# A change to a kernel

A Trainium2 kernel in raw Bass. Each change is traced through the code before it is run; then its result is given, and at the end why.

## The inputs

From the reference program:

~~~python
D_MODEL = 1024
BATCH = 1
SEQ = 1024
DEPTH = 1
D_MIX = D_MODEL
D_SSM = D_MIX // 2
SSM_GROUP = 16
N_SSM_GROUPS = D_SSM // SSM_GROUP
SSM_STATE = 64
N_DIR = 2
DT_MIN = 1e-3
DT_MAX = 1e-1
N_HEADS = 8
QK_NOPE_DIM = 64
QK_ROPE_DIM = 32
V_HEAD_DIM = 64
D_ATTN = N_HEADS * V_HEAD_DIM
Q_LORA_RANK = 256
KV_LORA_RANK = 128
ROPE_THETA = 10000.0
Q_BLOCK = 128
D_IN = D_SSM + Q_LORA_RANK + KV_LORA_RANK + QK_ROPE_DIM
N_EXPERTS = 64
TOP_K = 6
N_EXPERT_GROUPS = 8
TOPK_GROUPS = 4
D_EXPERT = 256
N_SHARED = 1
ROUTED_SCALE = 2.5
EXPERT_BLOCK = 128
DEEPNORM_ALPHA = (2 * DEPTH) ** 0.25
DEEPNORM_BETA = (8 * DEPTH) ** -0.25
LN_EPS = 1e-5
RMS_EPS = 1e-6
kernel_name = "hybrid_s5_mla_moe_deepnorm_encoder"
~~~

The reference program's inputs, by name, type and shape:

~~~text
x: float32 [1, 1024, 1024]
w_in: float32 [1, 1024, 928]
lam_re: float32 [1, 2, 32, 64]
lam_im: float32 [1, 2, 32, 64]
log_dt: float32 [1, 2, 32]
b_re: float32 [1, 2, 32, 64, 16]
b_im: float32 [1, 2, 32, 64, 16]
c_re: float32 [1, 2, 32, 16, 64]
c_im: float32 [1, 2, 32, 16, 64]
d_skip: float32 [1, 512]
w_glu: float32 [1, 512, 512]
b_glu: float32 [1, 512]
q_norm_g: float32 [1, 256]
w_uq: float32 [1, 256, 768]
kv_norm_g: float32 [1, 128]
w_ukv: float32 [1, 128, 1024]
w_o: float32 [1, 1024, 1024]
ln1_g: float32 [1, 1024]
ln1_b: float32 [1, 1024]
w_router: float32 [1, 1024, 64]
router_bias: float32 [1, 64]
we_gate: float32 [1, 64, 1024, 256]
we_up: float32 [1, 64, 1024, 256]
we_down: float32 [1, 64, 256, 1024]
ws_gate: float32 [1, 1024, 256]
ws_up: float32 [1, 1024, 256]
ws_down: float32 [1, 256, 1024]
ln2_g: float32 [1, 1024]
ln2_b: float32 [1, 1024]
~~~

## The kernel

This version passes the check below. Parts that the changes do not touch are left out, as marked.

~~~python
import math
from contextlib import ExitStack
import concourse.bass as bass
from concourse import mybir
f32 = mybir.dt.float32
i32 = mybir.dt.int32
u32 = mybir.dt.uint32
ALU = mybir.AluOpType
ACT = mybir.ActivationFunctionType
AX = mybir.AxisListType
P = 128
D = 1024
SEQ = 1024
T = 8
NC = SEQ // T
KD = D // P
D_SSM = 512
G = 32
CH = 16
N = 64
# ... lines 21 to 52 left out
    def sb(name, shape, dt):
        return ctx.enter_context(nc.sbuf_tensor(f"{stage}_{name}", shape, dt, side=side))
# ... lines 55 to 79 left out
    def link(self, ins):
        self.n += 1
        ins.then_inc(self.sem, 1)
        self.eng.wait_ge(self.sem, self.base + self.n)
C_ID, C_TRI, C_ONE, C_CHUNK, C_CHUNKR, C_COS, C_SIN, C_E, C_E128, C_TOK, C_PART, C_SGN, C_QUAD, C_END = [
    0, 128, 256, 384, 512, 640, 768, 896, 960, 1024, 1032, 1033, 1036, 1037]
def constants():
# ... lines 87 to 104 left out
    c[:, C_SGN] = np.where(p < N, 1.0, -1.0)
# ... lines 106 to 108 left out
def persistent(nc, ctx, k):
    sb, _, _ = makers(nc, ctx, "all")
# ... lines 111 to 120 left out
    k.chunk = const[:, C_CHUNK:C_CHUNK + NC]
    k.chunkr = const[:, C_CHUNKR:C_CHUNKR + NC]
    k.sgn = const[:, C_SGN:C_SGN + 1]
    k.sgn2pi = const[:, C_SGN + 1:C_SGN + 2]
    k.half_pi = const[:, C_SGN + 2:C_SGN + 3]
    k.part = const[:, C_PART:C_PART + 1]
# ... lines 127 to 129 left out
    k.cos_t, k.sin_t = [[k.x[:, at - 2 * u, :].rearrange("p (g n) -> p g n", n=NC) for u in range(2)] for at in (6, 7)]
# ... lines 131 to 141 left out
def phases(nc, dve, k, ch, b, u, d, turns, rounded):
    w = [P, 4, NC]
    fr = k.sin_t[u][:, d * 4:(d + 1) * 4, :]
    ch.link(nc.vector.tensor_tensor(fr, turns.unsqueeze(2).to_broadcast(w), (k.chunk, k.chunkr)[d].unsqueeze(1).to_broadcast(w), ALU.mult))
    ch.link(nc.vector.tensor_scalar(rounded, fr, ROUND, -ROUND, ALU.add, ALU.add))
    nc.vector.tensor_tensor(fr, fr, rounded, ALU.subtract).then_inc(k.ph_done, 1)
    dve.wait_ge(k.ph_done, b * 2 + d + 1)
def absolute_phases(nc, act, k, b, u):
    act.wait_ge(k.ph_done, b * 2 + 2)
    nc.scalar.activation(k.cos_t[u], k.sin_t[u], ACT.Abs).then_inc(k.abs_done, 1)
def turn_phases(nc, act, k, b, u):
    act.wait_ge(k.abs_done, b + 1)
    nc.scalar.activation(k.sin_t[u], k.sin_t[u], ACT.Sin, scale=k.sgn2pi)
    nc.scalar.activation(k.cos_t[u], k.cos_t[u], ACT.Sin, scale=-6.2831850, bias=k.half_pi).then_inc(k.tab_done, 1)
def load_heads(eng, k, h, u):
    eng.dma_start(k.wq[:, u], k.w_uq[0].rearrange("(k p) n -> p k n", p=P)[:, :, bass.ds(h * DQ, DQ)]).then_inc(k.head_in[u], 16)
    eng.dma_start(k.wkv[:, u, :], k.w_ukv[0][:, bass.ds(h * (NOPE + DV), NOPE + DV)]).then_inc(k.head_in[u], 16)
def project(nc, k, block):
    DG = 2 * G
    C1, C2 = 6.28125, TWO_PI - 6.28125
    PI = 3.1415925
    NCV = Q_RANK + KV_RANK + ROPE
    with ExitStack() as ctx:
        sb, ps, sem = makers(nc, ctx, "proj", k.held)
# ... lines 166 to 172 left out
        rms = sb("rms", [P, 2, T], f32)
        gq = sb("gq", [P, 2], f32)
        gkv = sb("gkv", [P, 1], f32)
        p_x = ps("p_x", [P, 2, KD, P])
        p_c = ps("p_c", [P, 2, 512])
        p_u = ps("p_u", [P, 2, 512])
        const_in, w_in, wu_in, g_in = sem("const_in"), sem("w_in"), sem("wu_in"), sem("g_in")
        k.u_out = sem("u_out")
        k.head_in = [sem(f"head_in{u}") for u in range(2)]
        x_in = [sem(f"x_in{t}") for t in range(T)]
        x_turned, xT_dve, xT_act = sem("x_turned"), sem("xT_dve"), sem("xT_act")
        c_done, c_read, sq_done, ms_done, rms_done = sem("c_done"), sem("c_read"), sem("sq_done"), sem("ms_done"), sem("rms_done")
        u_done, u_read, scaled, c_turned, cT_read, own = sem("u_done"), sem("u_read"), sem("scaled"), sem("c_turned"), sem("cT_read"), sem("own")
        lr = sb("lr", [DG, P], f32)
        li = sb("li", [DG, P], f32)
        dt = sb("dt", [DG, 2], f32)
        mag = sb("mag", [DG, P], f32)
        th = sb("th", [DG, P], f32)
        turns = sb("turns", [DG, P], f32)
        tmp = sb("tmp", [DG, 2, P], f32)
        cs = sb("cs", [DG, 2, P], f32)
        par = sb("par", [DG, 6, P], f32)
        ar, ai, kr, ki, t8, m8 = [par[:, i, :] for i in range(6)]
        prm = sb("prm", [P, 6, DG], f32)
# ... lines 197 to 203 stand in the diff
        p_p = p_x[:, 0, 0:4, :].rearrange("p k t -> p (k t)")
        lam_in, b_in, cm_in = sem("lam_in"), sem("b_in"), sem("cm_in")
        dt_done, lr_done, mag_done, ang_done, cs_done, par_done = sem("dt_done"), sem("lr_done"), sem("mag_done"), sem("ang_done"), sem("cs_done"), sem("par_done")
        par_turned, prm_kept, cm_turned = sem("par_turned"), sem("prm_kept"), sem("cm_turned")
        k.ph_done, k.abs_done, k.tab_done = sem("ph_done"), sem("abs_done"), sem("tab_done")
        k.u_read, k.c_turned, k.cT_read = u_read, c_turned, cT_read
        @block.sync
        def _(sp):
            sp.dma_start(k.const[:, :], k.consts).then_inc(const_in, 16)
            xv = k.x_in[0].rearrange("(c j) d -> c j d", j=T)
            wv = k.w_in[0].rearrange("(p k) n -> p k n", k=KD)
            for t in range(T):
                sp.dma_start(k.x[:, t, :], xv[:, t, :]).then_inc(x_in[t], 16)
                if t == 0:
                    sp.dma_start(w[:, :, D_SSM:], wv[:, :, D_SSM:]).then_inc(w_in, 16)
            sp.dma_start(w[:, :, 0:D_SSM], wv[:, :, 0:D_SSM]).then_inc(wu_in, 16)
            for kk in range(2):
                sp.dma_start(gq[:, kk:kk + 1], k.q_norm_g[0, kk * P:(kk + 1) * P].rearrange("(p o) -> p o", o=1)).then_inc(g_in, 16)
            sp.dma_start(gkv[:, :], k.kv_norm_g[0].rearrange("(p o) -> p o", o=1)).then_inc(g_in, 16)
            for half in range(2):
                cols = slice(half * N, (half + 1) * N)
                sp.dma_start(lr[:, cols], k.lam_re[0].rearrange("d g n -> (d g) n")).then_inc(lam_in, 16)
                sp.dma_start(li[:, cols], k.lam_im[0].rearrange("d g n -> (d g) n")).then_inc(lam_in, 16)
            sp.dma_start(dt[:, 0:1], k.log_dt[0].rearrange("d (g o) -> (d g) o", o=1)).then_inc(lam_in, 16)
            for half in range(2):
                rows, other = slice(half * N, (half + 1) * N), slice((1 - half) * N, (2 - half) * N)
                src = (k.b_re, k.b_im)[half][0].rearrange("d g n p -> n (d g) p")
                sp.dma_start(b1[rows, :, :], src).then_inc(b_in, 16)
                sp.dma_start(b2[other, :, :], src).then_inc(b_in, 16)
            for i, src in enumerate((k.c_re, k.c_im, k.c_re)):
                sp.dma_start(c_rows[:, :, i * N:(i + 1) * N],
                             src[0].rearrange("d g p n -> (d g p) n").rearrange("(a r) n -> r a n", r=P)).then_inc(cm_in, 16)
# ... lines 236 to 241 left out
        def _(pe):
# ... lines 243 to 252 left out
            def turn_c(t):
                pe.wait_ge(scaled, t + 1)
                if t >= 2:
                    pe.wait_ge(cT_read, t - 1)
# ... lines 257 to 276 left out
            for n in range(8):
# ... lines 278 to 283 left out
                if n == 4:
                    pe.wait_ge(cm_in, 48)
                    pe.wait_ge(prm_kept, 1)
                    for order in range(2):
                        for a in range(8):
                            last = nc.tensor.transpose(p_x[:, order, a, :], c_rows[:, a, order * N:order * N + P], k.ident)
# ... lines 290 to 302 left out
        def _(act):
            for t in range(T):
                act.wait_ge(x_turned, 2 * t + 2)
                nc.scalar.activation(xT[:, 4:8, t * P:(t + 1) * P], p_x[:, t % 2, 4:8, :], ACT.Copy).then_inc(xT_act, 1)
# ... lines 307 to 323 left out
            for n in range(8):
                m, half = n // 2, n % 2
                act.wait_ge(u_done, n + 1)
                nc.scalar.activation(uT[:, m, half * 512:(half + 1) * 512], p_u[:, n % 2, :], ACT.Copy).then_inc(u_read, 1)
# ... lines 328 to 332 left out
        def _(dve):
            ch = Chain(dve, own)
            tt, ts_, stt = nc.vector.tensor_tensor, nc.vector.tensor_scalar, nc.vector.scalar_tensor_tensor
# ... lines 336 to 345 left out
            ts_(lr[:, :], lr[:, :], -1e-4, None, ALU.min).then_inc(lr_done, 1)
            dve.wait_ge(dt_done, 1)
            dve.wait_ge(lr_done, 1)
            ch.link(ts_(th[:, :], li[:, :], dt[:, 1:2], None, ALU.mult))
            ch.link(ts_(turns[:, :], th[:, :], 1.0 / TWO_PI, ROUND, ALU.mult, ALU.add))
            ch.link(ts_(turns[:, :], turns[:, :], -ROUND, None, ALU.add))
            ch.link(stt(th[:, :], turns[:, :], -C1, th[:, :], ALU.mult, ALU.add))
            ch.link(stt(th[:, :], turns[:, :], -C2, th[:, :], ALU.mult, ALU.add))
            ch.link(ts_(th[:, :], th[:, :], PI, -PI, ALU.min, ALU.max))
            nc.vector.tensor_copy(tmp[:, 0, :], th[:, :])
            ch.link(stt(tmp[:, 1, :], th[:, :], -1.0, th[:, :], ALU.mult, ALU.max))
            ts_(tmp[:, 1, :], tmp[:, 1, :], -1.0, math.pi / 2, ALU.mult, ALU.add).then_inc(ang_done, 1)
# ... lines 358 to 360 left out
            c1, c2 = c[:, :, NCV - 32:NCV - 16], c[:, :, NCV - 16:NCV]
            dve.wait_ge(c_read, T)
            nc.vector.tensor_tensor(rot[:, 0], c1, k.cos, ALU.mult)
            nc.vector.tensor_tensor(rot[:, 1], c2, k.sin, ALU.mult)
            nc.vector.tensor_tensor(rot[:, 2], c1, k.sin, ALU.mult)
            ch.link(nc.vector.tensor_tensor(rot[:, 3], c2, k.cos, ALU.mult))
            nc.vector.tensor_tensor(c1, rot[:, 0], rot[:, 1], ALU.subtract)
            ch.link(nc.vector.tensor_tensor(c2, rot[:, 2], rot[:, 3], ALU.add))
# ... lines 369 to 382 left out
            ts_(cs[:, 0, :], ar, -1.0, None, ALU.add)
# ... lines 384 to 388 left out
            ch.link(tt(ki, tmp[:, 0, :], tmp[:, 1, :], ALU.subtract))
            tt(kr, kr, turns[:, :], ALU.mult)
            tt(ki, ki, turns[:, :], ALU.mult)
            ch.link(ts_(th[:, :], th[:, :], T / TWO_PI, None, ALU.mult))
            ch.link(ts_(cs[:, 1, :], th[:, :], ROUND, -ROUND, ALU.add, ALU.add))
            tt(t8, th[:, :], cs[:, 1, :], ALU.subtract)
# ... lines 395 to 403 left out
            wide = [P, DG, CH]
            krb, kib = prm[:, 2, :].unsqueeze(2).to_broadcast(wide), prm[:, 3, :].unsqueeze(2).to_broadcast(wide)
            ch.link(ts_(b2[:, :, :], b2[:, :, :], k.sgn, -1.0, ALU.mult, ALU.mult))
            tt(ba[:, :, :], b1[:, :, :], krb, ALU.mult)
            ch.link(tt(bb[:, :, :], b2[:, :, :], kib, ALU.mult))
            ch.link(tt(k.b1[:, :, :], ba[:, :, :], bb[:, :, :], ALU.add))
            tt(ba[:, :, :], b2[:, :, :], krb, ALU.mult)
            ch.link(tt(bb[:, :, :], b1[:, :, :], kib, ALU.mult))
            ch.link(tt(k.b2[:, :, :], ba[:, :, :], bb[:, :, :], ALU.subtract))
            nc.vector.memset(k.pw[:, 0, :, 0:1], 1.0)
            nc.vector.memset(k.pw[:, 1, :, 0:1], 0.0)
            nc.vector.tensor_copy(k.pw[:, 0, :, 1], prm[:, 0, :])
            ch.link(nc.vector.tensor_copy(k.pw[:, 1, :, 1], prm[:, 1, :]))
            for m in (1, 2, 4):
                w = [P, DG, m]
                re, im = k.pw[:, 0, :, 1:1 + m], k.pw[:, 1, :, 1:1 + m]
                sr, si = k.pw[:, 0, :, m:m + 1].to_broadcast(w), k.pw[:, 1, :, m:m + 1].to_broadcast(w)
                tt(pt[:, 0, :, 0:m], re, sr, ALU.mult)
                tt(pt[:, 1, :, 0:m], im, si, ALU.mult)
                tt(pt[:, 2, :, 0:m], re, si, ALU.mult)
                ch.link(tt(pt[:, 3, :, 0:m], im, sr, ALU.mult))
                tt(k.pw[:, 0, :, 1 + m:1 + 2 * m], pt[:, 0, :, 0:m], pt[:, 1, :, 0:m], ALU.subtract)
                ch.link(tt(k.pw[:, 1, :, 1 + m:1 + 2 * m], pt[:, 2, :, 0:m], pt[:, 3, :, 0:m], ALU.add))
            for i in range(2):
                ch.link(nc.vector.tensor_copy(k.pb[:, i, :, :], k.pw[:, i, :, ::-1]))
# ... lines 429 to 438 stand in the diff
                dve.wait_ge(c_turned, t + 1)
                nc.vector.tensor_scalar(k.cqT[:, 0, cols], p_c[:, t % 2, 0:P], gq[:, 0:1], None, ALU.mult)
                nc.vector.tensor_scalar(k.cqT[:, 1, cols], p_c[:, t % 2, P:2 * P], gq[:, 1:2], None, ALU.mult)
                nc.vector.tensor_scalar(k.ckvT[:, cols], p_c[:, t % 2, 2 * P:3 * P], gkv[:, 0:1], None, ALU.mult)
                for u in range(2):
                    last = nc.vector.tensor_copy(k.kT[NOPE:DQ, u, cols], p_c[NOPE:DQ, t % 2, 3 * P:4 * P])
                last.then_inc(cT_read, 1)
                if t in (3, 5):
                    b = (t - 3) // 2
                    for d in range(2):
                        at = d * G + b * 4
                        phases(nc, dve, k, ch, b, b, d, prm[:, 4, at:at + 4], k.x[:, 0, 0:4 * NC].rearrange("p (g n) -> p g n", g=4))
def gelu_cube(nc, k, m):
    return nc.vector.scalar_tensor_tensor(k.glu_a[m], k.glu_a[m], 1.0 / CUBE, k.glu_s[m], ALU.add, ALU.mult)
def gelu_sigmoid(nc, k, m):
    return nc.scalar.activation(k.glu_a[m], k.glu_a[m], ACT.Sigmoid, scale=GELU * CUBE)
def gelu_product(nc, k, m):
    return nc.vector.tensor_tensor(k.glu_s[m], k.glu_s[m], k.glu_a[m], ALU.mult)
def attend_and_scan(nc, k, block):
    SCALE = DQ ** -0.5
    GB = 4
    NG = 2 * GB
    S = T + 1
    with ExitStack() as ctx:
        sb, ps, sem = makers(nc, ctx, "att", k.held)
        wq, wkv, w_in = k.wq, k.wkv, k.head_in
        q = sb("q", [P, T, DQ], f32)
        qT = sb("qT", [DQ, 2, SEQ], f32)
        v = sb("v", [P, 2, T, DV], f32)
        nmax = sb("nmax", [P, 2], f32)
        total = sb("total", [P, 4], f32)
        rtotal = sb("rtotal", [P, 2], f32)
        pr = sb("pr", [P, SEQ], f32)
        prT = sb("prT", [P, T, P], f32)
        U = k.ring_a[:, :].rearrange("p (g n) -> p g n", g=G)
        ta = sb("ta", [P, GB, S, CH], f32)
        tb = sb("tb", [P, GB, S, CH], f32)
# ... lines 476 to 483 stand in the diff
        kt = sb("kt", [P, GB, T * CH], f32)
        gr = sb("gr", [P, GB, NC], f32)
# ... lines 486 to 492 stand in the diff
        p_s = ps("p_s", [P, SEQ])
        p_t = ps("p_t", [P, T, P])
        p_o = ps("p_o", [P, 512])
        p_p = ps("p_p", [P, 512])
        p_v = ps("p_v", [P, 2, GB, NC])
        banks = [p_t[:, 4 * half:4 * half + 4, :].rearrange("p k t -> p (k t)") for half in range(2)]
        quarters = p_p[:, :].rearrange("p (r n) -> p r n", r=GB)
        kT = k.kT
        part_done, part_kept, q_rotated = sem("part_done"), sem("part_kept"), sem("q_rotated")
        scored, topped, probs, p_turned, pT_kept = sem("scored"), sem("topped"), sem("probs"), sem("p_turned"), sem("pT_kept")
        o_done, o_read, own = sem("o_done"), sem("o_read"), sem("own")
        u_in, y_out, kt_in = sem("u_in"), sem("y_out"), sem("kt_in")
        vs_done, vs_turned, vsT_kept, ed_done = sem("vs_done"), sem("vs_turned"), sem("vsT_kept"), sem("ed_done")
        k_done, k_kept, ka_done = sem("k_done"), sem("k_kept"), sem("ka_done")
        v_done, v_read, g_done, y_done, y_kept, own_s = sem("v_done"), sem("v_read"), sem("g_done"), sem("y_done"), sem("y_kept"), sem("own_s")
        skip_done, cubed, squared, s_sig, yu_in = sem("skip_done"), sem("cubed"), sem("squared"), sem("s_sig"), [sem(f"yu_in{m}") for m in range(4)]
        w_glu_in, skip_in = sem("w_glu_in"), sem("skip_in")
        PARTS = ("q", "q", "k", "k", "qT", "qT", "v")
        NP = len(PARTS)
# ... lines 512 to 519 stand in the diff
            def batch(b):
                sp.wait_ge(ka_done, b + 1)
                for j in range(T):
                    sp.dma_start(kt[j * CH:(j + 1) * CH, :, :],
                                 ka[:, :, T - 1 - j:2 * T - 1 - j, :].rearrange("c g l d -> c g (l d)")).then_inc(kt_in, 16)
                sp.wait_ge(y_kept, b + 1)
                for j in range(T):
                    sp.dma_start(yv[j][:, bass.ds(b * GB, GB), :], ysb[j * CH:(j + 1) * CH, :, :]).then_inc(y_out, 16)
            sp.sem_inc(y_out, 1)
            uv = k.u_d.rearrange("(g c) (j n) -> j c g n", c=CH, j=T)
            yv = k.ys_d.rearrange("(g c) (j n) -> j c g n", c=CH, j=T)
            sp.wait_ge(k.u_out, 16 * 4)
            sp.wait_ge(k.u_read, 8)
            sp.wait_ge(k.c_turned, T)
            sp.wait_ge(k.cT_read, T)
            for first, end in ((0, 2 * GB), (2 * GB, G)):
                for j in range(T):
                    sp.dma_start(U[j * CH:(j + 1) * CH, first:end, :], uv[j][:, first:end, :]).then_inc(u_in, 16)
            with sp.Fori(0, HEADS // 2 - 1) as hh:
                for u in range(2):
                    h = hh * 2 + u
                    sp.wait_ge(part_done, h * NP + NP)
                    load_heads(sp, k, h + 2, u)
                    batch(h)
            for m in range(4):
# ... lines 545 to 552 left out
            sp.wait_ge(g_done, 2 * (HEADS - 1))
            for m in range(2):
                sp.dma_start(k.glu_s[m], k.ys_d[m * P:(m + 1) * P, :]).then_inc(yu_in[m], 16)
            sp.wait_ge(g_done, 2 * HEADS)
# ... lines 557 to 563 left out
        def _(pe):
# ... lines 565 to 571 left out
            def part(h, u, i, p_p=p_p):
# ... lines 573 to 578 left out
                                                    wq[:, u, kk, :], start=(kk == 0), stop=(kk == 1))
                elif what == "k":
                    last = nc.tensor.matmul(p_p[0:NOPE, :], wkv[:, u, 0:NOPE], k.ckvT[:, second * 512:(second + 1) * 512],
                                            start=True, stop=True)
                elif what == "v":
                    for t in range(T):
                        last = nc.tensor.matmul(p_p[:, t * DV:(t + 1) * DV], k.ckvT[:, t * P:(t + 1) * P], wkv[:, u, NOPE:],
                                                start=True, stop=True)
                else:
                    if second == 0:
                        pe.wait_ge(q_rotated, h + 1)
                    for r in range(4):
                        last = nc.tensor.transpose(p_p[0:DQ, r * P:(r + 1) * P], q[:, second * 4 + r, :], k.ident)
                last.then_inc(part_done, 1)
            def turn_vs(b, d):
                pe.wait_ge(vs_done, b * 2 + d + 1)
                for r in range(GB):
                    last = nc.tensor.transpose(quarters[:, r, :], vs[:, d * GB + r].rearrange("p j c -> p (j c)"), k.ident)
                last.then_inc(vs_turned, 1)
            def kernels(b, d):
                pe.wait_ge(ed_done, b * 2 + 2 - d)
                for r in range(GB):
                    last = nc.tensor.matmul(quarters[0:CH, r, :], bs[:, d * GB + r, :],
                                            ed1[:, d * GB + r, d:d + T, :].rearrange("p j c -> p (j c)"), start=True, stop=True)
                last.then_inc(k_done, 1)
# ... lines 604 to 613 stand in the diff
                pe.wait_ge(g_done, b * 2 + 2)
                for r in range(GB):
                    out = quarters[:, r, :]
# ... lines 617 to 625 stand in the diff
                h = hh * 2 + u
                kept = h * NP + NP
                for t in range(T):
                    n = h * T + t
                    pe.wait_ge(probs, n + 1)
                    if t + 1 < T:
                        scores(h, u, t + 1)
                    elif following:
                        scores(h + 1, 1 - u, 0)
                    if t == 3:
                        if following:
                            pe.wait_ge(part_kept, kept + 3)
                        else:
                            pe.wait_ge(k_kept, h * 2 + 2)
                        outputs(h)
                    for half in range(2):
                        for r in range(4):
                            j = half * 4 + r
                            last = nc.tensor.transpose(p_t[:, j, :], pr[:, j * P:(j + 1) * P], k.ident)
                        last.then_inc(p_turned, 1)
                    if following and t < NP:
                        if t == 0:
                            pe.wait_ge(w_in[1 - u], (hh + u) * 32 + 32)
                            pe.wait_ge(part_kept, kept)
# ... lines 650 to 654 left out
                        elif t == 6:
                            pe.wait_ge(vsT_kept, h * 2 + 3)
                        else:
                            pe.wait_ge(part_kept, kept + t)
                        part(h + 1, 1 - u, t)
                    if t == 1:
                        effects(h, 1)
                    if t == 7 and following:
# ... lines 663 to 670 left out
                    if t == 0:
                        if following:
# ... lines 673 to 676 left out
                    if following and t in (5, 6):
                        pe.wait_ge(part_kept, kept + t + 1)
                        turn_vs(h + 1, t - 5)
                    if following and t == 7:
                        pe.wait_ge(vsT_kept, h * 2 + 4)
# ... lines 682 to 684 left out
            for j, i in enumerate(FIRST_ORDER):
                pe.wait_ge(k.cT_read, 4 if j < 2 else T)
                if j >= 2:
                    pe.wait_ge(part_kept, j - 1)
                part(0, 0, i, banks[j % 2])
            pe.wait_ge(k.cT_read, T)
# ... lines 691 to 693 left out
            pe.wait_ge(vsT_kept, 1)
# ... lines 695 to 697 left out
            pe.wait_ge(vsT_kept, 2)
            kernels(0, 1)
            with pe.Fori(0, HEADS // 2 - 1) as hh:
                for u in range(2):
                    head(hh, u, True)
            head(HEADS // 2 - 1, 0, True)
            head(HEADS // 2 - 1, 1, False)
        @block.scalar
        def _(act):
            def keep_part(h, u, i, nth=None, p_p=p_p):
                what, second = PARTS[i], PARTS[:i].count(PARTS[i])
                act.wait_ge(part_done, h * NP + (i + 1) if nth is None else nth)
                if what == "q":
                    last = nc.scalar.activation(q[:, 4 * second:4 * second + 4, :].rearrange("p t n -> p (t n)"), p_p[:, 0:4 * DQ], ACT.Copy)
                elif what == "k":
                    last = nc.scalar.activation(kT[0:NOPE, u, second * 512:(second + 1) * 512], p_p[0:NOPE, :], ACT.Copy)
                elif what == "v":
                    last = nc.scalar.activation(v[:, u].rearrange("p t n -> p (t n)"), p_p[:, :], ACT.Copy)
                else:
                    last = nc.scalar.activation(qT[:, u, second * 512:(second + 1) * 512], p_p[0:DQ, :], ACT.Copy, scale=SCALE)
                last.then_inc(part_kept, 1)
            def exponent(n, t):
                act.wait_ge(topped, n + 1)
                nc.scalar.activation(pr[:, :], p_s[:, :], ACT.Exp, bias=nmax[:, t % 2:t % 2 + 1],
                                     accum_out=total[:, t % 4:t % 4 + 1]).then_inc(probs, 1)
# ... lines 723 to 730 stand in the diff
                if d:
                    nc.scalar.activation(ka[:, :, 0:T, :], got, ACT.Copy).then_inc(k_kept, 1)
                else:
                    nc.scalar.activation(kd[:, :, :], got[:, :, 0, :], ACT.Copy)
                    nc.scalar.activation(ka[:, :, T:, :], got[:, :, 1:, :], ACT.Copy).then_inc(k_kept, 1)
            def keep_outputs(b):
                act.wait_ge(y_out, b * 16 * T + 1)
                act.wait_ge(y_done, b + 1)
                nc.scalar.activation(ysb[:, :, :], quarters, ACT.Copy).then_inc(y_kept, 1)
            def head(hh, u, following, more):
                h = hh * 2 + u
                for t in range(T):
                    n = h * T + t
                    if t == 3:
                        if following:
                            turn_phases(nc, act, k, h + 1, 1 - u)
                            nc.scalar.activation(warm[:, :], k.half_pi, ACT.Exp)
                        keep_outputs(h)
                    for half in range(2):
                        act.wait_ge(p_turned, 2 * n + half + 1)
                        nc.scalar.activation(prT[:, 4 * half:4 * half + 4, :], p_t[:, 4 * half:4 * half + 4, :], ACT.Copy).then_inc(pT_kept, 1)
                    if following and t < NP:
                        keep_part(h + 1, 1 - u, t)
                    if following or t + 1 < T:
# ... lines 755 to 757 left out
                    if following and t in (5, 6):
# ... lines 759 to 761 left out
                    if following and t == 7:
                        keep_kernels(h + 1, 1)
                    if not following and t in (4, 5, 6):
# ... lines 765 to 769 left out
            act.wait_ge(k.cT_read, T)
# ... lines 771 to 784 left out
        def _(dve):
            tt = nc.vector.tensor_tensor
            def rotate(ch, h, kept=None):
# ... lines 788 to 793 left out
                tt(q1, rot[:, 0], rot[:, 1], ALU.subtract)
                tt(q2, rot[:, 2], rot[:, 3], ALU.add).then_inc(q_rotated, 1)
                dve.wait_ge(q_rotated, h + 1)
            def top(n, t):
                dve.wait_ge(scored, n + 1)
                nc.vector.tensor_reduce(nmax[:, t % 2:t % 2 + 1], p_s[:, :], AX.X, ALU.max, negate=True).then_inc(topped, 1)
            def finish(ch, h, t):
                dve.wait_ge(o_done, h * T + (t + 1))
                ch.link(nc.vector.reciprocal(rtotal[:, t % 2:t % 2 + 1], total[:, t % 4:t % 4 + 1]))
                nc.vector.tensor_scalar(k.o[:, t, bass.ds(h * DV, DV)], p_o[:, 0:DV],
                                        rtotal[:, t % 2:t % 2 + 1], None, ALU.mult).then_inc(o_read, 1)
            def combine(ch, out, pr, pi, x, y, op, n):
                w = [P, GB, n, CH]
                tt(ta[:, :, 0:n, :], pr.unsqueeze(3).to_broadcast(w), x.unsqueeze(2).to_broadcast(w), ALU.mult)
                ch.link(tt(tb[:, :, 0:n, :], pi.unsqueeze(3).to_broadcast(w), y.unsqueeze(2).to_broadcast(w), ALU.mult))
                return tt(out, ta[:, :, 0:n, :], tb[:, :, 0:n, :], op)
            def of(b, d):
                return bass.ds(b * GB + d * G, GB)
            def inputs(ch, b, d):
                dg = of(b, d)
                pw = k.pb[:, :, dg, 1:S] if d == 0 else k.pw[:, :, dg, 0:T]
                combine(ch, vs[:, d * GB:(d + 1) * GB], pw[:, 0], pw[:, 1], k.b1[:, dg, :], k.b2[:, dg, :], ALU.add, T).then_inc(vs_done, 1)
                dve.wait_ge(vs_done, b * 2 + d + 1)
            def edge(ch, b, d):
                dg = of(b, d)
                pw = (k.pw, k.pb)[d][:, :, dg, :]
# ... lines 820 to 839 stand in the diff
                    if d:
                        src, out = src[:, ::-1], out[:, ::-1]
# ... lines 842 to 849 stand in the diff
                tt(ka[:, :, T - 1, :], ka[:, :, T - 1, :], kd[:, :, :], ALU.add).then_inc(ka_done, 1)
            def skipped(m):
                y = k.glu_s[m]
                dve.wait_ge(yu_in[m], 32)
                if m == 0:
                    dve.wait_ge(skip_in, 16 * 8)
                nc.vector.scalar_tensor_tensor(y, k.glu_a[m], skip[:, m:m + 1], y, ALU.mult, ALU.add).then_inc(skip_done, 1)
            def cube(m):
                dve.wait_ge(squared, m + 1)
                gelu_cube(nc, k, m).then_inc(cubed, 1)
            def head(hh, u, following, more):
                h = hh * 2 + u
                ch = Chain(dve, own, h * LINKS + 1)
                chs = Chain(dve, own_s, h * (FIRST + SECOND + MORE) - (0 if more or following else MORE) + FIRST)
                for t in range(T):
                    if following or t + 1 < T:
                        top(h * T + (t + 1), (t + 1) % T)
                    if t == 0:
# ... lines 868 to 874 stand in the diff
                        rotate(ch, h + 1)
                    if more and t in (3, 4):
                        d = t - 3
# ... lines 878 to 885 stand in the diff
                        skipped(t - 4)
                    if not following and t in (5, 6, 7):
                        cube(t - 5)
                    if not following and t == 7:
                        skipped(3)
                    finish(ch, h, t)
                assert ch.n == LINKS or not following, ch.n
# ... lines 893 to 901 stand in the diff
            chs = Chain(dve, own_s)
            inputs(chs, 0, 0)
            inputs(chs, 0, 1)
            rotate(Chain(dve, own), 0, 3)
# ... lines 906 to 912 stand in the diff
                    head(hh, u, True, True)
            head(HEADS // 2 - 1, 0, True, False)
            head(HEADS // 2 - 1, 1, False, False)
def shared_gate_up(nc, k, n, part, sums):
    half, f = n // KF, n % KF
    for kk in range(KD):
        last = nc.tensor.matmul(sums[:, part * 512:(part + 1) * 512], k.ws_gu[:, kk, part * F + f * P:part * F + (f + 1) * P],
                                k.x1T[:, kk, half * 512:(half + 1) * 512], start=(kk == 0), stop=(kk == KD - 1))
    return last
def load_gate_up(eng, k, slot, expert):
    one = bass.ds(expert, 1)
    for part, w in enumerate((k.we_gate, k.we_up)):
        eng.dma_start(k.moe_gu[slot][:, part, :], w[0].rearrange("e (p k) f -> e p (k f)", k=KD)[one].rearrange("e p w -> (e p) w")).then_inc(k.gu_in[slot], 16)
def load_down(eng, k, slot, expert):
    eng.dma_start(k.moe_dn[slot][:, :], k.we_down[0].rearrange("e (p k) n -> e p (k n)", k=KF)[bass.ds(expert, 1)].rearrange("e p w -> (e p) w")).then_inc(k.dn_in[slot], 16)
def load_expert(eng, k, slot, expert):
    load_gate_up(eng, k, slot, expert)
    load_down(eng, k, slot, expert)
def mix_norm_route(nc, k):
    with ExitStack() as ctx:
        sb, ps, sem = makers(nc, ctx, "mix", k.held)
        w_o = k.mix_w
        w_r = sb("w_r", [P, KD, N_EXPERTS], f32)
        r_bias = sb("r_bias", [P, N_EXPERTS], f32)
        g1 = sb("g1", [P, D], f32)
        b1 = sb("b1", [P, D], f32)
# ... lines 939 to 995 left out
        def _(sp):
            sp.dma_start(k.mix_w[:, :, :], k.w_o[0].rearrange("(k p) n -> p k n", p=P)).then_inc(k.mix_w_in, 16)
            sp.dma_start(g1[:, :], k.ln1_g.to_broadcast([P, D])).then_inc(ln_in, 16)
            sp.dma_start(b1[:, :], k.ln1_b.to_broadcast([P, D])).then_inc(ln_in, 16)
# ... lines 1000 to 1005 left out
            for part in range(BLOCKS // P):
                sp.dma_start(k.slot_d[part * P * P:(part + 1) * P * P, :].rearrange("(b s) o -> b (s o)", s=P),
# ... lines 1008 to 1030 left out
        def _(pool):
            def scatter(t):
                pool.wait_ge(dest_done, t + 1)
                for q in range(TOP_K):
                    n = t * TOP_K + q
                    nc.gpsimd.indirect_dma_start(k.slot_d[:, :], bass.IndirectOffsetOnAxis(ap=k.dest[:, n:n + 1], axis=0),
# ... lines 1037 to 1042 left out
            nc.gpsimd.indirect_dma_start(entries[0:OVER, :, :].rearrange("b s o -> b (s o)"), None,
                                         k.slot_d.rearrange("(b s) o -> b (s o)", s=P),
                                         bass.IndirectOffsetOnAxis(ap=where_i[0:OVER, 1:2], axis=0)).then_inc(over_in, 16)
        @block.tensor
        def _(pe):
# ... lines 1048 to 1117 left out
            def shared(n, part):
# ... lines 1119 to 1122 left out
                last = shared_gate_up(nc, k, n, part, p_m[:, n % 2, :])
                if part:
# ... lines 1125 to 1143 left out
            for n in range(2, 4):
                for part in range(2):
                    shared(n, part)
# ... lines 1147 to 1155 left out
        def _(act):
            def keep_oT(t):
                act.wait_ge(o_turned, t + 1)
                nc.scalar.activation(oT[:, t % 2, :, :].rearrange("p k t -> p (k t)"), p_o[:, :], ACT.Copy).then_inc(oT_done, 1)
# ... lines 1160 to 1184 left out
            for t in range(T):
                act.wait_ge(x_turned, 2 * t + 2)
                nc.scalar.activation(k.x1T[:, :, t * P:(t + 1) * P], p_x[:, :, :], ACT.Copy).then_inc(xT_act, 1)
# ... lines 1188 to 1198 left out
        def _(dve):
            ch = Chain(dve, own)
            def norm(t):
# ... lines 1202 to 1217 left out
                ch.link(nc.vector.scalar_tensor_tensor(r[:, :], r[:, :], mv[:, t % 2, 0:1], g1[:, :], ALU.subtract, ALU.mult))
                dve.wait_ge(std_done, t + 1)
                ch.link(nc.vector.reciprocal(rstd[:, :], std[:, t % 2:t % 2 + 1]))
                nc.vector.scalar_tensor_tensor(xt, r[:, :], rstd[:, 0:1], b1[:, :], ALU.mult, ALU.add).then_inc(x1_done, 1)
# ... lines 1222 to 1251 left out
            def place(t):
# ... lines 1253 to 1258 left out
                ch.link(nc.vector.tensor_scalar(level[:, :], level[:, :], ROUND, ROUND, ALU.add, ALU.subtract))
# ... lines 1260 to 1307 left out
            ch.link(nc.vector.tensor_scalar(le[:, :], over_end[:, :], k.part, None, ALU.is_le))
# ... lines 1309 to 1312 left out
            ch.link(nc.vector.scalar_tensor_tensor(where[:, 2:3], where[:, 2:3], -1.0, k.part, ALU.mult, ALU.add))
# ... lines 1314 to 1328 left out
def moe_experts(nc, k):
    E = N_EXPERTS
    with ExitStack() as ctx:
        sb, ps, sem = makers(nc, ctx, "moe", k.held)
# ... lines 1333 to 1342 left out
        b2 = sb("b2", [P, D], f32)
# ... lines 1344 to 1375 left out
        def _(sp):
# ... lines 1377 to 1379 left out
            sp.dma_start(b2[:, :], k.ln2_b.to_broadcast([P, D])).then_inc(ln_in, 16)
# ... lines 1381 to 1390 left out
            def load_over(j, v):
                expert = sp.value_load(k.over_expert[0:1, bass.ds(j, 1)], min_val=0, max_val=E - 1)
# ... lines 1393 to 1416 left out
        def _(pool):
            def gather(n, col, u, c, free=None):
                if free is not None:
                    pool.wait_ge(x_turned, free)
                nc.gpsimd.tensor_copy(idx[:, c, :], k.block_idx[:, bass.ds(col, 1), :].rearrange("p b g -> p (b g)")).then_inc(idx_done, 1)
                pool.wait_ge(idx_done, n + 1)
                pool.sem_inc(idx_seen, 1)
                for g in range(NQ):
                    nc.gpsimd.indirect_dma_start(xg[:, u, g, :], None, x1_quarters,
                                                 bass.IndirectOffsetOnAxis(ap=idx[:, c, g:g + 1], axis=0),
                                                 bounds_check=NQ * SEQ - 1, oob_is_err=False).then_inc(xg_in[u], 16)
            def scatter(n, u, c, first=False):
# ... lines 1429 to 1433 left out
                nc.gpsimd.indirect_dma_start(k.sum_d[:, :], bass.IndirectOffsetOnAxis(ap=idx[:, c, NQ:NQ + 1], axis=0),
# ... lines 1435 to 1531 left out
        def _(act):
# ... lines 1533 to 1535 left out
            def keep_y(e, u, col, sent=True):
# ... lines 1537 to 1539 left out
                nc.scalar.activation(y[:, u, 0:512], p_y[:, 0:512], ACT.Copy, scale=k.block_w[:, bass.ds(col, 1)]).then_inc(y_act, 1)
# ... lines 1541 to 1573 left out
            for t in range(T):
# ... lines 1575 to 1577 left out
                nc.scalar.activation(junk[:, :], k.x[:, t, :], ACT.Copy, accum_out=tot[:, 0, t:t + 1]).then_inc(added, 1)
# ... lines 1579 to 1584 left out
        def _(dve):
# ... lines 1586 to 1600 left out
            def keep_y(e, u, col, sent=True):
# ... lines 1602 to 1604 left out
                nc.vector.tensor_scalar(y[:, u, 512:D], p_y[:, 512:D], k.block_w[:, bass.ds(col, 1)], None, ALU.mult).then_inc(y_dve, 1)
# ... lines 1606 to 1662 left out
            def finish(t):
                dve.wait_ge(std_done, t + 1)
                ch.link(nc.vector.reciprocal(rstd[:, t:t + 1], std[:, t:t + 1]))
                nc.vector.scalar_tensor_tensor(k.x[:, t, :], k.x[:, t, :], rstd[:, t:t + 1], b2[:, :], ALU.mult, ALU.add).then_inc(out_done, 1)
            for t in range(T):
                center(t)
                if t:
                    finish(t - 1)
                spread(t)
            finish(T - 1)
def lay_ring(k, ring):
    GU, DN = KD * 2 * F, KF * D
    k.sT = k.ring_a[:, :].rearrange("p (k t) -> p k t", k=4)
    k.mix_w = ring[:, 0:KD * D].rearrange("p (k n) -> p k n", k=KD)
    k.x1T = ring[:, KD * D:KD * D + KD * SEQ].rearrange("p (k t) -> p k t", k=KD)
    places = [DN + e * (GU + DN) for e in range(RING - 2)]
    pairs = [k.ring_a[:, :]] + [ring[:, at:at + GU] for at in places] + [k.o[:, :, :].rearrange("p t n -> p (t n)")]
    k.moe_gu = [tile.rearrange("p (h w) -> p h w", h=2) for tile in pairs]
    k.moe_dn = [ring[:, at:at + DN] for at in [0] + [at + GU for at in places] + [(RING - 2) * (GU + DN) + DN]]
def build(nc, k):
    with ExitStack() as ctx:
        k.held, k.late = [], []
        persistent(nc, ctx, k)
        shared = ctx.enter_context(ExitStack())
# ... lines 1687 to 1693 stand in the diff
                k.m8 = sb("m8", [P, 2 * G], f32)
                with ExitStack() as latents:
                    sb, _, _ = makers(nc, latents, "latents", side="right")
                    k.cqT = sb("cqT", [P, 2, SEQ], f32)
                    k.ckvT = sb("ckvT", [P, SEQ], f32)
                    k.kT = sb("kT", [DQ, 2, SEQ], f32)
                    k.wq = sb("wq", [P, 2, 2, DQ], f32)
                    k.wkv = sb("wkv", [P, 2, NOPE + DV], f32)
                    mixer_tile, _, _ = makers(nc, mixers, "mixers")
                    k.o = mixer_tile("o", [P, T, 512], f32)
                    block = latents.enter_context(nc.Block())
                    project(nc, k, block)
                    k.ring_a = mixer_tile("ring_a", [P, KD * 2 * F], f32)
                    k.glu_w = mixer_tile("glu_w", [P, 4, D_SSM], f32)
                    k.glu_b = mixer_tile("glu_b", [P, 4], f32)
                    attend_and_scan(nc, k, block)
            ring_b = mixer_tile("ring_b", [P, (RING - 2) * KD * 2 * F + RING * KF * D], f32)
            lay_ring(k, ring_b)
            sb, _, sem = makers(nc, shared, "shared", k.late, side="right")
            k.block_idx = sb("block_idx", [P, COLS, NQ + 1], i32)
            k.block_w = sb("block_w", [P, COLS], f32)
            k.ws_dn = sb("dn", [P, KF, D], f32)
            k.s_hT = sb("hT", [P, KF, SEQ], f32)
            k.ws_in = sem("ws_in")
# ... lines 1718 to 1747 left out
~~~

## The check

Each version is built for the chip and then run in the instruction-level simulator with its race detector on. The run must end, and the outputs must be finite and agree with the reference within bounds. A version can fail by a data race, a semaphore race, a deadlock, NaN or inf, wrong values, a read of memory that it has not written, or a refusal by the build. The simulator fills memory that was never written with NaN and refuses most reads of bytes that still belong to an earlier tile. The race detector takes semaphore waits and drains, with what follows from them, as order. Queue order serves between TensorE's matmuls and transposes, except in the row-tile case below; on another engine it does not order a compute instruction's write after an earlier compute instruction's read, whatever the distance. It also counts as data races, when nothing orders them, two engines on one PSUM bank and 32-partition quadrant, reads included; two matmuls from different row tiles of one tiling mode into one bank and quadrant; and two Pool instructions in which different Q7 cores both read or both write the same 16 partitions, the cores being counted from each operand's start partition. A wait on an engine's compute instruction covers its earlier compute instructions. Most reads of SBUF or PSUM bytes last written under another tensor's name are refused, padding included.

## Change 1, to the kernel above

~~~diff
--- before.py
+++ after.py
@@ -197,7 +197,7 @@
         b1 = sb("b1", [P, DG, CH], f32)
         b2 = sb("b2", [P, DG, CH], f32)
         c_rows = sb("c_rows", [P, 8, 3 * N], f32)
-        ba, bb = k.e1, k.f2
+        ba, bb = k.e1, k.c2
         spare = k.pb[:, :, :, :].rearrange("p i g s -> p (i g s)")
         pt = spare[:, 0:4 * DG * 4].rearrange("p (i g m) -> p i g m", i=4, g=DG)
         rot = spare[:, 0:4 * T * (ROPE // 2)].rearrange("p (i t f) -> p i t f", i=4, t=T)
@@ -429,10 +429,8 @@
             dve.wait_ge(cm_turned, 1)
             cr = p_x[:, 0].rearrange("p a (g c) -> p (a g) c", c=CH)
             ci = p_x[:, 1].rearrange("p a (g c) -> p (a g) c", c=CH)
-            nc.vector.tensor_copy(k.c1[:, :, :], cr)
             nc.vector.tensor_copy(k.c2[:, :, :], ci)
             ts_(k.e1[:, :, :], cr, k.sgn, None, ALU.mult)
-            ts_(k.f2[:, :, :], ci, k.sgn, -1.0, ALU.mult, ALU.mult)
             dve.wait_ge(g_in, 48)
             for t in range(T):
                 cols = slice(t * P, (t + 1) * P)
@@ -476,8 +474,7 @@
         vs = sb("vs", [P, NG, T, CH], f32)
         bs = sb("bs", [P, NG, CH], f32)
         ed1 = sb("ed1", [P, NG, S, CH], f32)
-        ed2 = sb("ed2", [P, NG, T, CH], f32)
-        vsT = sb("vsT", [P, NG, 3 * N], f32)
+        vsT = sb("vsT", [P, NG, P], f32)
         ysb = sb("ysb", [P, GB, NC], f32)
         ka = sb("ka", [CH, GB, 2 * T - 1, CH], f32)
         kd = sb("kd", [CH, GB, CH], f32)
@@ -486,7 +483,6 @@
         skip = sb("skip", [P, 4], f32)
         warm = sb("warm", [P, 1], f32)
         gc = sb("gc", [P, NG, NC + 1], f32)
-        gsn = sb("gsn", [P, NG, NC + 1], f32)
         flat = [x[:, :, :, :].rearrange("p g s c -> p (g s c)") for x in (ta, tb)]
         ra, rb = [x[:, 0:GB * NC].rearrange("p (g n) -> p g n", g=GB) for x in flat]
         rot = flat[0][:, 0:4 * T * (ROPE // 2)].rearrange("p (i t f) -> p i t f", i=4, t=T)
@@ -512,8 +508,8 @@
         ROTATE = 3
         FIRST_ORDER = (0, 2, 1, 3, 6, 4, 5)
         LINKS = T + 1
-        FIRST = 2 * 1 + 2 * 1 + 2
-        SECOND = 2 * 3 + 2
+        FIRST = 2 * 1 + 2 * 1
+        SECOND = 2 * 4
         MORE = 2 * 2
         @block.sync
         def _(sp):
@@ -604,10 +600,9 @@
             def effects(b, d):
                 pe.wait_ge(vsT_kept, b * 2 + d + 1)
                 pe.wait_ge(v_read, b * 2 + d + 1)
-                for part in range(2):
-                    for r in range(GB):
-                        last = nc.tensor.matmul(p_v[:, part, r, :], vsT[:, d * GB + r, part * N:part * N + P],
-                                                U[:, bass.ds(b * GB + r, 1), :].rearrange("p a n -> p (a n)"), start=True, stop=True)
+                for r in range(GB):
+                    last = nc.tensor.matmul(p_v[:, d, r, :], vsT[:, d * GB + r, :],
+                                            U[:, bass.ds(b * GB + r, 1), :].rearrange("p a n -> p (a n)"), start=True, stop=True)
                 last.then_inc(v_done, 1)
             def outputs(b):
                 pe.wait_ge(kt_in, b * 16 * T + 16 * T)
@@ -617,9 +612,7 @@
                     nc.tensor.matmul(out, kt[:, r, :], U[:, bass.ds(b * GB + r, 1), :].rearrange("p a n -> p (a n)"), start=True, stop=False)
                     for d in range(2):
                         gd = d * GB + r
-                        nc.tensor.matmul(out, ed1[:, gd, 1 - d:1 - d + T, :].rearrange("p j c -> p (j c)"), gc[:, gd, d:d + NC],
-                                         start=False, stop=False)
-                        last = nc.tensor.matmul(out, ed2[:, gd].rearrange("p j c -> p (j c)"), gsn[:, gd, d:d + NC],
+                        last = nc.tensor.matmul(out, ed1[:, gd, 1 - d:1 - d + T, :].rearrange("p j c -> p (j c)"), gc[:, gd, d:d + NC],
                                                 start=False, stop=(d == 1))
                 last.then_inc(y_done, 1)
             def head(hh, u, following):
@@ -723,8 +716,7 @@
             def keep_vsT(b, d):
                 own_rows = slice(d * GB, (d + 1) * GB)
                 act.wait_ge(vs_turned, b * 2 + d + 1)
-                nc.scalar.activation(vsT[:, own_rows, 0:P], quarters, ACT.Copy)
-                nc.scalar.activation(vsT[:, own_rows, P:3 * N], quarters[:, :, 0:N], ACT.Copy).then_inc(vsT_kept, 1)
+                nc.scalar.activation(vsT[:, own_rows, :], quarters, ACT.Copy).then_inc(vsT_kept, 1)
             def keep_kernels(b, d):
                 got = quarters[0:CH].rearrange("c g (l d) -> c g l d", d=CH)
                 act.wait_ge(k_done, b * 2 + 2 - d)
@@ -820,20 +812,19 @@
                 nc.vector.tensor_copy(bs[:, d * GB:(d + 1) * GB, :], k.b1[:, dg, :])
                 combine(ch, ed1[:, d * GB:(d + 1) * GB], pw[:, 0], pw[:, 1], k.e1[:, dg, :], k.c2[:, dg, :], ALU.subtract, S).then_inc(ed_done, 1)
                 dve.wait_ge(ed_done, b * 2 + (2 - d))
-            def other_edge(ch, b, d):
-                dg = of(b, d)
-                pw = k.pw[:, :, dg, 1:S] if d == 0 else k.pb[:, :, dg, 0:T]
-                ch.link(combine(ch, ed2[:, d * GB:(d + 1) * GB], pw[:, 0], pw[:, 1], k.f2[:, dg, :], k.c1[:, dg, :], ALU.subtract, T))
+            def crossed(ch, src, sin_t):
+                nc.vector.tensor_tensor(rb[0:N], src[N:P], sin_t[N:P], ALU.mult)
+                ch.link(nc.vector.tensor_tensor(rb[N:P], src[0:N], sin_t[0:N], ALU.mult))
             def states(ch, b, u, d):
                 own_rows = slice(d * GB, (d + 1) * GB)
                 cos_t, sin_t = k.cos_t[u], k.sin_t[u]
                 if d == 0:
                     dve.wait_ge(k.tab_done, b + 1)
                 dve.wait_ge(v_done, b * 2 + d + 1)
-                tt(ra, p_v[:, 0], cos_t[:, own_rows, :], ALU.mult)
-                ch.link(tt(rb, p_v[:, 1], sin_t[:, own_rows, :], ALU.mult))
+                tt(ra, p_v[:, d], cos_t[:, own_rows, :], ALU.mult)
+                crossed(ch, p_v[:, d], sin_t[:, own_rows, :])
                 dve.sem_inc(v_read, 1)
-                ch.link(tt(ra, ra, rb, ALU.add))
+                ch.link(tt(ra, ra, rb, ALU.subtract))
                 for r in range(GB):
                     decay = k.m8[:, bass.ds(b * GB + d * G + r, 1)].to_broadcast([P, NC])
                     src, out = ra[:, r, :], gr[:, r, :]
@@ -842,8 +833,9 @@
                     last = nc.vector.tensor_tensor_scan(out, decay, src, 0.0, ALU.mult, ALU.add)
                 ch.link(last)
                 off = 1 - d
-                tt(gc[:, own_rows, off:off + NC], gr[:, :, :], cos_t[:, own_rows, :], ALU.mult)
-                tt(gsn[:, own_rows, off:off + NC], gr[:, :, :], sin_t[:, own_rows, :], ALU.mult).then_inc(g_done, 1)
+                tt(ra, gr[:, :, :], cos_t[:, own_rows, :], ALU.mult)
+                crossed(ch, gr, sin_t[:, own_rows, :])
+                tt(gc[:, own_rows, off:off + NC], ra, rb, ALU.add).then_inc(g_done, 1)
                 dve.wait_ge(g_done, b * 2 + d + 1)
             def add_kernels(b):
                 dve.wait_ge(k_kept, b * 2 + 2)
@@ -868,7 +860,6 @@
                         states(chs, h, u, 0)
                     if t == 1:
                         add_kernels(h)
-                        other_edge(chs, h, 0)
                     if t == 2:
                         states(chs, h, u, 1)
                     if following and t == ROTATE:
@@ -878,8 +869,6 @@
                         phases(nc, dve, k, chs, h + 2, u, d, k.t8[:, of(h + 2, d)], ra)
                     if following and t in (4, 5):
                         inputs(chs, h + 1, t - 4)
-                    if following and t == 5:
-                        other_edge(chs, h + 1, 1)
                     if following and t in (6, 7):
                         edge(chs, h + 1, 7 - t)
                     if not following and t in (4, 5, 6):
@@ -893,9 +882,9 @@
                 assert chs.n == SECOND + (FIRST if following else 0) + (MORE if more else 0), chs.n
             dve.wait_ge(k.c_turned, T)
             dve.wait_ge(k.u_read, 8)
-            for g in (gc, gsn):
-                nc.vector.memset(g[:, 0:GB, 0:1], 0.0)
-                nc.vector.memset(g[:, GB:NG, NC:NC + 1], 0.0)
+            dve.wait_ge(k.cT_read, T)
+            nc.vector.memset(gc[:, 0:GB, 0:1], 0.0)
+            nc.vector.memset(gc[:, GB:NG, NC:NC + 1], 0.0)
             dve.sem_inc(o_read, 1)
             dve.wait_ge(k.u_out, 16 * 4)
             dve.sem_inc(v_read, 1)
@@ -906,7 +895,6 @@
             edge(chs, 0, 1)
             top(0, 0)
             edge(chs, 0, 0)
-            other_edge(chs, 0, 1)
             assert chs.n == FIRST
             with dve.Fori(0, HEADS // 2 - 1) as hh:
                 for u in range(2):
@@ -1687,7 +1675,7 @@
         with ExitStack() as mixers:
             with ExitStack() as states:
                 sb, _, _ = makers(nc, states, "states", side="right")
-                k.b1, k.b2, k.c1, k.c2, k.e1, k.f2 = [sb(n, [P, 2 * G, CH], f32) for n in ("b1", "b2", "c1", "c2", "e1", "f2")]
+                k.b1, k.b2, k.c2, k.e1 = [sb(n, [P, 2 * G, CH], f32) for n in ("b1", "b2", "c2", "e1")]
                 k.pw = sb("pw", [P, 2, 2 * G, T + 1], f32)
                 k.pb = sb("pb", [P, 2, 2 * G, T + 1], f32)
                 k.t8 = sb("t8", [P, 2 * G], f32)
~~~

### Trace

1. The hunks, in order.
- project: `ba, bb = k.e1, k.c2`; the scratch `bb` moves from `k.f2`.
- project, after `cm_turned`: the copies into `k.c1` and `k.f2` go.
- attend: `ed2` and `gsn` go, and `vsT` shrinks from 192 to 128 columns.
- Constants: `FIRST` is 4 and `SECOND` is 8.
- PE `effects`: one product per r, into `p_v[:, d, r, :]`.
- PE `outputs`: one product per d, `ed1` with `gc`.
- ACT `keep_vsT`: one copy.
- DVE: `other_edge` goes, `crossed` comes, and `states` is rewritten.
- `head` and the prologue lose three `other_edge` calls, and the prologue gains `dve.wait_ge(k.cT_read, T)`.
- build: `k.c1` and `k.f2` are not allocated.

2. Scratch `bb`. The last read is `ch.link(tt(k.b2[...], ba, bb, ALU.subtract))`, and its link waits. `tensor_copy(k.c2, ci)` comes afterwards, so neither write-after-read nor write-after-write is open. The shape [P, 64, 16] equals that of `k.f2`.

3. Who writes `k.e1` and `k.c2` before `edge` reads them? Both are written in project with no link. The later `last.then_inc(cT_read, 1)` is on the same engine, and the prologue waits for `cT_read` at T = 8. A wait covers earlier instructions, so the values have landed. In the printed lines the readers of `k.c1`, and of `k.f2` apart from its use as the scratch `bb`, were `other_edge` alone. The left-out lines cannot be checked for others.

4. Forward rotation. `sin_t` is made by Sin with `scale=k.sgn2pi`, so the lower 64 rows hold +s and the upper 64 rows hold -s, given `C_SGN` as +1/-1. Formerly part 1 held [im; re], giving ra = [re·c + im·s; im·c - re·s]. Now `rb[0:N] = src[N:P]*sin_t[N:P]` = -im·s, and `rb[N:P]` = re·s. The new SUBTRACT gives [re·c + im·s; im·c - re·s]. The two are equal.

5. Backward rotation. `gc` = [gre·c - gim·s; gim·c + gre·s]. `ed1` = pr·e1 - pi·c2, with e1 = [cre; -cim] and c2 = [cim; cre], is [Re(pC); -Im(pC)]. The old second term used `f2` = [-cim; cre] and `c1` = [cre; cim], so `ed2` = [-Im; Re]. Against [gre·s; -gim·s] it gives -Im·gre·s - Re·gim·s. The new form gives Re·(-gim·s) - Im·(gre·s), the same. Do the powers agree? For d=0 `ed1` is sliced 1:9 and `ed2` used pw 1:S; for d=1 the slice is 0:8 and `ed2` used pb 0:T. They match. The `off` column of `gc` is unchanged, and its edge columns are still zeroed.

6. Operand legality of `crossed`. In the first call in0 is PSUM partitions 64..127 and in1 is SBUF from 64, with output from 0. That is one PSUM input. In the second call `gr[N:P]` and `sin_t[N:P]` both start at 64, and the other half has both at 0. The Trainium skill's page on VectorE defines the hang-prone instruction as one whose two SBUF inputs start in different quadrants; none does here. That page tracks the start quadrants of reads and writes separately, and 64 rows starting at 0 or 64 stay within the partitions. All operands are [64, 4, 128].

7. Order inside `states`. `tt(ra, p_v[:, d], cos)` and the first half-product have no link, but the link on the second half-product covers all three. Then `v_read` is incremented, so the PE cannot overwrite the bank early. The subtract is linked and the scan is linked. The new `tt(ra, gr, cos)` overwrites `ra` after the scan's link. `crossed` overwrites `rb`, which the subtract read before its own link. The link in `crossed` then orders both products before the add into `gc`. The add increments `g_done`, which is waited for at b*2+d+1, so the next user of `ta`/`tb` is ordered too.

8. PSUM. One d of `p_v` is 4*128*4 = 2048 bytes, one bank. For b=0, d=0: `v_read` ≥ 1, from the prologue increment. For d=1: ≥ 2, after states(0,0). For b=7, d=1: ≥ 16, met by 1 + 15. Each group starts and stops at once in separate columns. In `outputs` the bank is shared by four r in turn. Each starts with the `kt` product and finishes before the next begins; the last `ed1` product has `stop=(d == 1)`. `last` is assigned.

9. Is `gc` overwritten while `outputs(b-1)` still reads it? `states(b, 0)` waits for `v_done` at 2b+1. The PE issue of effects(b,0) is in left-out lines. For d=1, effects(b,1) stands at t == 1 of head b, after outputs(b-1) at t == 3 of head b-1. The write of `gc` has the same gate as before. `ed1` is rewritten at t = 6 after `finish` of t=5 has waited for `o_done`, which PE issues past outputs(h).

10. `vsT`. `quarters` is [P, 4, 128], matching `vsT[:, own_rows, :]`. The weight slice 0:128 equals the old part 0. The single copy carries `vsT_kept`, so the count is unchanged.

11. Chain counts. Prologue: two inputs and two edges, one link each, 4 = `FIRST`. `states`: crossed, subtract, scan, crossed, 4 links; twice gives 8 = `SECOND`. Two `phases` give 4 = `MORE`. A head 0..5 has 16. Head 6 starts at 6*16+4 = 100 and has 12. Head 7 starts at 7*16-4+4 = 112. Both agree and the assert holds.

12. Waits tied to the removed blocks. `ed2` had no semaphore but its own links, `gsn` carried `g_done` and the `gc` add carries it now, and `kernels` uses `ed_done`, untouched. At the end of `states` for d=1 in head h the `g_done` wait also covers the last table reads before `phases` for h+2.

13. Layout. `gc` sits lower by 4096 (`ed2`) + 2048 (`vsT`) = 6144 bytes, over other project buffers. Its memsets come before `dve.wait_ge(k.u_out, 64)`. Could they hit bytes the u DMAs still read from `uT`? The allocation of `uT` is in left-out lines, so its place cannot be formed. If the bytes are those of `gq`, `gkv` or other DVE operands, the added `cT_read` wait closes it. PE and ACT readers are covered by `c_turned` and `u_read`. Nothing printed shows an overlap with `uT`. Space shrinks on both sides, so the change brings no limit nearer.

14. Weighing. Algebra, counts, banks and engine rules hold. The riskiest new access is the early memset of `gc` at its new address, closed as far as printed by `dve.wait_ge(k.cT_read, T)`; what remains is the unseen place of `uT`. The next riskiest is `crossed` writing across partition halves, closed by `ch.link` on its second product. The forecast is a pass, with a small chance of a data race on the memset.

Verdict before the run: it passes the check (chance of passing: 83 in 100).

### Result

The version passed the check. It also gave the right result on a Trainium2 chip.

## Why change 1 passed

A near version failed with a data race:

~~~text
RaceCondition: Single-core race (core 0)
WRITE(att_gc) without proper synchronization with prior op READ(proj_gq) which is DVE instruction #157, but this WRITE is only synchronized with DVE instructions through #150.
Prior Instruction I-739 : DVE TensorScalarPtr out=[dt.float32@latents_cqT_set+1920:[[2048, 128], [1, 128]]] in=[dt.float32@proj_p_c_set+640:[[1024, 128], [1, 128]], dt.float32@proj_gq_set+1:[[2, 128], [1, 1]]] op0=AluOpType.mult reverse0=False op1=AluOpType.bypass reverse1=False apply_transpose=False is_tensor_scalar_addr=False is_scalar_tensor_tensor=False is_tensor_tensor_scan=False negate_second_output=False 
[cut]
~~~

From that version to this one:

~~~diff
--- before.py
+++ after.py
@@ -883,4 +883,5 @@
             dve.wait_ge(k.c_turned, T)
             dve.wait_ge(k.u_read, 8)
+            dve.wait_ge(k.cT_read, T)
             nc.vector.memset(gc[:, 0:GB, 0:1], 0.0)
             nc.vector.memset(gc[:, GB:NG, NC:NC + 1], 0.0)
~~~

The version holds because the moved tensor `gc` is not cleared until project's last DVE reads have completed. With `ed2` gone and `vsT` narrowed, `gc` starts 6144 bytes lower per partition, and the message shows that it then lies over project's `gq`.

The last readers of `gq` are the `tensor_scalar` instructions that write `k.cqT[:, 0, cols]` and `k.cqT[:, 1, cols]`. They carry no increment. The later `last.then_inc(cT_read, 1)` on the same engine covers them.

In the near version the memsets of `gc` follow only `dve.wait_ge(k.c_turned, T)` and `dve.wait_ge(k.u_read, 8)`, which signal PE and ACT work. The message names WRITE(att_gc) against READ(proj_gq) of DVE instruction #157, with order known only through #150. The printed instruction reads `proj_gq_set+1`, that is `gq[:, 1:2]`. Nothing had waited for the last of these reads.

The one added line, `dve.wait_ge(k.cT_read, T)`, waits for the eighth increment and so covers that read. The deciding rule is the check's: queue order on an engine other than TensorE does not order a compute instruction's write after an earlier compute instruction's read, and a wait on an engine's compute instruction covers its earlier compute instructions.

The rewritten `states` also keeps its values: `crossed` supplies the swapped halves with a sign, and SUBTRACT then ADD restore the old sums.

The trace in hindsight. The forecast was right. Step 13 decided it: it raised the memset of `gc` at its lower address, supposed `gq` among the bytes, and closed that with the `cT_read` wait. The message confirms the overlap. Steps 4 and 5 close the arithmetic, and 11 the link counts.

Step 9 holds in "has the same gate as before": the write of `gc` still follows the same wait on `v_done`, and of the links before it only the one in the second `crossed` is new.

Step 13 left the place of `uT` open, resting on left-out lines; the passing run reports no race there. Steps 3 and 9 also leaned on left-out lines, and the pass shows no unseen reader of `k.c1` or `k.f2`.

To carry over. When removing or shrinking buffers moves a later tensor down over an earlier stage's operands, check that its first write follows a wait covering the last reads of those operands, even when reader and writer share the Vector engine.
